# A change to a kernel

A Trainium2 kernel in Tile. Each change is traced through the code before it is run; then its result is given, and at the end why.

## The inputs

From the reference program:

~~~python
D_MODEL = 1024
BATCH = 1
SEQ = 1024
DEPTH = 1
N_MEM = 256
D_MIX = D_MODEL
ML_HEADS = 4
ML_DH = D_MIX // 2 // ML_HEADS
ML_W = ML_HEADS * ML_DH
ML_CHUNK = 64
CONV_W = 4
FX_HEADS = 8
FX_DH = (D_MIX - ML_W) // FX_HEADS
FX_W = FX_HEADS * FX_DH
Q_BLOCK = 128
X_HEADS = 4
X_DH = D_MODEL // X_HEADS
D_FF = 4 * D_MODEL
EPS = 1e-6
IN_SIZES = (2 * ML_W, ML_W, ML_W, ML_HEADS, ML_HEADS, FX_W, FX_W, FX_W, FX_HEADS)
IN_COLS = 4 * ML_W + 2 * ML_HEADS + 3 * FX_W + FX_HEADS
kernel_name = "hymba_mlstm_fox_hybrid"
_drawn_inputs = setup_inputs
def setup_inputs(seed: int = 0) -> dict:
    key = jax.random.key(seed)
    ks = jax.random.split(key, 24)
    f32 = jnp.float32
    def w(k, shape, fan_in):
        return jax.random.normal(k, shape, f32) * (fan_in ** -0.5)
    def gain(k, shape):
        return 1.0 + 0.1 * jax.random.normal(k, shape, f32)
    def small(k, shape):
        return 0.01 * jax.random.normal(k, shape, f32)
    return {
        "x": jax.random.normal(ks[0], (BATCH, SEQ, D_MODEL), f32),
        "mem": jax.random.normal(ks[1], (BATCH, N_MEM, D_MODEL), f32),
        "ln1": gain(ks[2], (DEPTH, D_MODEL)),
        "w_in": w(ks[3], (DEPTH, D_MODEL, IN_COLS), D_MODEL),
        "ml_conv_w": w(ks[4], (DEPTH, CONV_W, 2 * ML_W), CONV_W),
        "ml_conv_b": small(ks[5], (DEPTH, 2 * ML_W)),
        "ml_b_i": small(ks[6], (DEPTH, ML_HEADS)),
        "ml_b_f": 3.0 + 0.1 * jax.random.normal(ks[7], (DEPTH, ML_HEADS), f32),
        "ml_norm": gain(ks[8], (DEPTH, ML_W)),
        "fx_b_f": 3.0 + 0.1 * jax.random.normal(ks[9], (DEPTH, FX_HEADS), f32),
        "w_out": w(ks[10], (DEPTH, D_MIX, D_MODEL), D_MIX),
        "ln_x": gain(ks[11], (DEPTH, D_MODEL)),
        "ln_mem": gain(ks[12], (DEPTH, D_MODEL)),
        "w_xq": w(ks[13], (DEPTH, D_MODEL, D_MODEL), D_MODEL),
        "w_xkv": w(ks[14], (DEPTH, D_MODEL, 2 * D_MODEL), D_MODEL),
        "w_xo": w(ks[15], (DEPTH, D_MODEL, D_MODEL), D_MODEL),
        "ln2": gain(ks[16], (DEPTH, D_MODEL)),
        "w_ff1": w(ks[17], (DEPTH, D_MODEL, D_FF), D_MODEL),
        "w_ff2": w(ks[18], (DEPTH, D_FF, D_MODEL), D_FF),
        "ln_f": gain(ks[19], (D_MODEL,)),
    }
def setup_inputs(seed=0):
    import zlib
    import numpy as np
    out = dict(_drawn_inputs(seed))
    spreads = {}
    factors = {'ml_conv_b': 8.0,
     'ml_b_i': 64.0,
     'ml_b_f': 30.192,
     'fx_b_f': 31.696,
     'ln_x': 5.23,
     'ln_mem': 3.704}
    for name, (base, spread) in spreads.items():
        noise = np.random.default_rng([zlib.crc32(name.encode()), seed]).standard_normal(out[name].shape)
        drawn = base * np.exp(spread * noise) if base else spread * noise
        out[name] = __import__('jax').numpy.asarray(drawn.astype(out[name].dtype))
    for name, factor in factors.items():
        out[name] = (out[name] * factor).astype(out[name].dtype)
    return out
~~~

## The kernel

This version passes the check below. Parts that the changes do not touch are left out, as marked.

~~~python
from contextlib import ExitStack, contextmanager
import numpy as np
import concourse.bass as bass
import concourse.tile as tile
from concourse import mybir
from concourse._compat import with_exitstack
F32 = mybir.dt.float32
F32R = mybir.dt.float32r
AF = mybir.ActivationFunctionType
ALU = mybir.AluOpType
PSUM = bass.MemoryType.PSUM
DRAM = bass.MemoryType.DRAM
COMPUTE = (mybir.EngineType.PE, mybir.EngineType.Activation, mybir.EngineType.DVE, mybir.EngineType.Pool)
P = 128
T = 1024
TH = 512
D = 1024
KT = D // P
NM = 256
MLH = 4
FXH = 8
FXD = 64
XH = 4
DFF = 4096
KX = 1
CA, CB = {0: (2, 2), 1: (1, 2), 2: (1, 4)}[KX]
EPS = 1e-6
BIG = 1e30
def log1p_poly(degree=11):
    n = 400
    t = np.cos(np.pi * (np.arange(n) + 0.5) / n)
    x = (t + 1) / 2
    c = np.polynomial.chebyshev.Chebyshev.fit(x, np.log1p(x) / x, degree - 1, domain=[0, 1])
    return [float(v) for v in c.convert(kind=np.polynomial.Polynomial).coef[::-1]]
@with_exitstack
def hybrid_layer(ctx: ExitStack, tc: tile.TileContext, a: dict, out: bass.AP):
    nc = tc.nc
    v, s, g = nc.vector, nc.scalar, nc.gpsimd
    pool = ctx.enter_context(tc.tile_pool(name="sb", bufs=1))
    psum = ctx.enter_context(tc.tile_pool(name="ps", bufs=1, space=PSUM))
    dram = ctx.enter_context(tc.tile_pool(name="dr", bufs=1, space=DRAM))
    count = [0]
    def name(tag):
        count[0] += 1
        return f"{tag}_{count[0]}"
    def sb(tag, shape, bufs, dt=F32):
        return pool.tile(shape, dt, tag=tag, name=name(tag), bufs=bufs)
    def act(dt=F32R):
        return sb("act", [P, 8, TH], 7, dt)
    def quarters(dt=F32):
        t = act(dt).rearrange("p (i a) b -> p i (a b)", i=4)
        return [t[:, i] for i in range(4)]
    BUFS = dict(a=1, b=2, c=2, d=2, e=2, f=2, p=2, y=1)
    def w4(shape=(P, 1024), dt=F32):
        t = sb("w4", [P, 1024], 5, dt)[: shape[0]]
        return t.rearrange("p (a b) -> p a b", b=shape[2]) if len(shape) == 3 else t
    def z4():
        return sb("z4", [P, T + 3], 2)
# ... lines 59 to 65 stand in the diff
    def sc():
        return ps_tile("sc")
    def tp():
        return ps_tile("tp")
    def ov_():
        return ps_tile("ov")
    turn = [0]
    banks = ["mm", "tp", "m2", "tp"]
    def mm():
        tag = banks[turn[0] % len(banks)]
        turn[0] += 1
        return ps_tile(tag)
    def const(n, shape, dt=F32):
        return pool.tile(shape, dt, tag=n, name=n, bufs=1)
    load = nc.sync.dma_start
    ones = const("ones", [P, 1])
    g.memset(ones, 1.0)
    ident = const("ident", [P, P])
    g.memset(ident, 1.0)
    g.affine_select(out=ident, in_=ident, pattern=[[-1, P]], compare_op=ALU.is_equal, fill=0.0, base=0, channel_multiplier=1)
    BF16 = mybir.dt.bfloat16
    causal = const("causal", [P, TH], BF16)
    g.memset(causal, 0.0)
    g.affine_select(out=causal, in_=causal, pattern=[[-1, TH]], compare_op=ALU.is_ge, fill=-BIG, base=TH - P, channel_multiplier=1)
    half = const("half", [P, 8])
    g.memset(half, -0.5)
    vec = const("vec", [P, a["vec"].shape[1]])
    busy = ov_()
    for _ in range(15):
        nc.tensor.matmul(busy[:, :P], ident, ident, start=True, stop=True)
    def split(hi, lo, src, scale=None):
        if scale is None:
            s.activation(hi, src, AF.Copy)
            return v.tensor_tensor(out=lo, in0=src, in1=hi.bitcast(F32), op=ALU.subtract)
        else:
            s.activation(hi, src, AF.Copy, scale=scale)
            return v.scalar_tensor_tensor(out=lo, in0=src, scalar=scale, in1=hi.bitcast(F32), op0=ALU.mult, op1=ALU.subtract)
    spare = {}
    last_of = {}
    @contextmanager
    def in_order(engines=COMPUTE):
        traced = nc.cur_bb.bb.instructions
        last = traced[-1]
        yield
        start = next(k for k in reversed(range(len(traced))) if traced[k] is last) + 1
        for i in traced[start:]:
            if i.engine not in engines:
                continue
# ... lines 114 to 121 left out
    def rotate(*tags):
        spare[tags] = spare.get(tags, -1) + 1
        return w2(tags[spare[tags] % len(tags)])
    def weights(src, n=1024):
        return weight_parts(weight_load(src, n))
    def weight_load(src, n=1024):
        raw = sb("wr", [P, 1024], 2)[:, :n]
        load(raw, src)
        return raw
    def weight_parts(raw):
        n = raw.shape[1]
        hi = sb("wh", [P, 1024], 3, F32R)[:, :n]
        lo = sb("wl", [P, 1024], 3, F32R)[:, :n]
        split(hi, lo, raw)
        return hi, lo
    def mm3(ps, w, x, first, last, more=False):
        nc.tensor.matmul(ps, w[1], x[0], start=first, stop=False, skip_group_check=more)
        nc.tensor.matmul(ps, w[0], x[1], start=False, stop=False, skip_group_check=more)
        nc.tensor.matmul(ps, w[0], x[0], start=False, stop=last, skip_group_check=more)
    def both(pair, f):
        return f(pair[0]), f(pair[1])
    def rsqrt_cols(out_, sums, scale, n, over=None):
        var = col("var", n)
        if over is None:
            v.tensor_scalar(out=var, in0=sums, scalar1=scale, scalar2=EPS, op0=ALU.mult, op1=ALU.add)
        else:
            e = col("t", n)
            v.scalar_tensor_tensor(out=e, in0=over, scalar=EPS, in1=over, op0=ALU.mult, op1=ALU.mult)
            v.scalar_tensor_tensor(out=var, in0=sums, scalar=scale, in1=e, op0=ALU.mult, op1=ALU.add)
        y = col("y", n)
        g.tensor_tensor(out=y, in0=var, in1=half[:, :n], op=ALU.pow)
        t = col("t", n)
# ... lines 154 to 156 left out
    def spread(ps, cols, n):
        for t in range(n):
            nc.tensor.matmul(ps[:, t * P : (t + 1) * P], cols[:, t : t + 1].broadcast_to([P, P]), ident, start=True, stop=True)
    def sum_cols(ps, src, n):
        for t in range(n):
            nc.tensor.matmul(ps[:, t : t + 1], src[:, t * P : (t + 1) * P], ones, start=True, stop=True)
    def square_sum(acc, x, first, by=s, add=v):
        sq = acc if first else w2("c")[:, : x.shape[-1]]
        if by is s:
            s.activation(sq, x, AF.Square)
        else:
            by.tensor_tensor(out=sq, in0=x, in1=x, op=ALU.mult)
        if not first:
            add.tensor_tensor(out=acc, in0=sq, in1=acc, op=ALU.add)
    def rsqrt_sums(acc, r, nt, parts=1, bank=None, over=None):
        ps = (bank or ov_)()
        for t in range(nt):
            for e in range(parts):
                at = (e * nt + t) * P
                nc.tensor.matmul(ps[:, t : t + 1], acc[:, at : at + P], ones, start=e == 0, stop=e == parts - 1)
        rsqrt_cols(r, ps[:, :nt], 1.0 / D, nt, over)
    def rsqrt_row(acc, r, nt, parts=1, bank=None, over=None):
        rsqrt_sums(acc, r, nt, parts, bank, over)
        rb = (bank or ov_)()
        spread(rb, r, nt)
        return rb[:, : nt * P]
    rowd = dram.tile([4, T], F32, name="rowd")
    def to_row(dst, cols, n, at, bank=None):
        ps = (bank or ov_)()
        nc.tensor.transpose(ps[:n, :P], cols, ident)
        s.activation(dst[:n, :P], ps[:n, :P], AF.Copy)
        load(at.rearrange("o (t q) -> (o t) q", t=n), dst[:n, :P])
        w = min(dst.shape[1], n * P)
        return load(dst, at[:, :w].broadcast_to([P, w]))
    row = const("row", [P, T])
    rcol = const("rcol", [P, 8])
    def proj(w, x, tiles, kn=KT, order=None, into=None):
        wv = both(w, lambda t: t.rearrange("p (k c) -> p k c", k=kn))
        for half, n in order or [(hf, n) for n in range(tiles) for hf in range(2)]:
            ps = mm() if into is None else into
            for k in range(kn):
                mm3(ps, both(wv, lambda t: t[:, k, n * P : (n + 1) * P]), both(x[half], lambda t: t[:, k]), k == 0, k == kn - 1)
            yield n, half, ps
    VEC = {}
    at = 0
    for n_, w_ in (("ln1", 8), ("ln_x", 8), ("ln_mem", 8), ("ln2", 8), ("ln_f", 8), ("conv_w", 32), ("conv_b", 8), ("ml_norm", 4), ("b_i", 1), ("b_f", 1)):
        VEC[n_] = at
        at += w_
    load(vec, a["vec"])
    kxd = dram.tile([XH, P, 2, 2, NM], F32, name="kxd")
    vxd = dram.tile([XH, P, 2, 2, NM], F32, name="vxd")
    hmd = dram.tile([P, 2, KT, NM], F32, name="hmd")
    rcol_m = const("rcol_m", [P, 2])
    def mem_prepare():
        acc = w2("b")
        for i in range(KT // 2):
            raw = w2("ffde"[i])
            load(raw.rearrange("p (k c) -> p k c", k=2), a["mem"][:, 2 * i : 2 * i + 2])
            traced = len(nc.cur_bb.bb.instructions)
            square_sum(acc, raw, i == 0)
            hi = w2("p", dt=F32R)
            for e in range(2):
                c = slice(e * NM, e * NM + NM)
                gain = vec[:, VEC["ln_mem"] + 2 * i + e :][:, 0:1]
                split(hi[:, c], raw[:, c].bitcast(F32R), raw[:, c], gain)
# ... lines 222 to 229 left out
            for p_, t in enumerate((hi.bitcast(F32), raw)):
                load(hmd[:, p_, 2 * i : 2 * i + 2], t.rearrange("p (k c) -> p k c", k=2))
        rsqrt_sums(acc, rcol_m, 2, 2)
# ... lines 233 to 239 left out
    def mv_sink(t, c, ps):
        o = mv[c][:, t].rearrange("p (h e c) -> p h e c", h=2, e=2)
        split(o[:, :, 0], o[:, :, 1], ps.rearrange("p (h c) -> p h c", h=2), rcol[:, t : t + 1])
# ... lines 243 to 247 left out
    raws = [sb("wr", [P, 1024], 2) for _ in range(2)]
# ... lines 249 to 260 left out
    ws = [(sb("wh", [P, 1024], 3, F32R), sb("wl", [P, 1024], 3, F32R)) for _ in range(2)] + [(w4(dt=F32R), z4()[:, :1024].bitcast(F32R))]
    ws = [both(w, lambda z: z[:, : n * WV].rearrange("p (k c) -> p k c", k=n)) for w, n in zip(ws, (3, 3, 2))]
    tiles = [[ps_tile(t)[:, :WV] for t in ts] for ts in (("mm", "tp", "m2", "tp"), ("sc", "sc", "sc"))]
    def cut_x(hf, k):
        split(h[hf][0][:, k], h[hf][1][:, k], xs[hf][k], vec[:, VEC["ln1"] + k :][:, 0:1])
# ... lines 266 to 269 left out
    def cut_w(k):
        w = both(ws[k // 3], lambda z: z[:, k % 3, :256])
        split(*w, raws[k // 4][:, k % 4 * 256 : k % 4 * 256 + 256])
    def cut_gates(i):
        w = both(ws[i], lambda z: z[:, :, 256:])
        split(*w, wg_raw[:, 3 * i : min(3 * i + 3, KT)])
    wide = [w4() for _ in range(3)]
    pairs_ = lambda hf, k: (xa, xb)[hf][:, k - 1 : k + 1].rearrange("p a b -> p (a b)")
    def square_to(t, hf, k):
        s.activation(t, pairs_(hf, k), AF.Square)
# ... lines 280 to 282 left out
    GW = 12
    z, e, q, lf = (small[:, i:j].rearrange("p (t c) -> p t c", c=c) for i, j, c in ((0, 128, GC), (128, 224, GW), (224, 320, GW), (320, 416, GW)))
    def first_sink(hf, t):
        ps = tiles[hf][t]
# ... lines 287 to 300 left out
        cut_x(1, 0)
        add_to(wide[0], wide[2])
        cut_x(1, 1)
        add_to(wide[0], wide[1])
        for k in range(2, 6):
            cut_x(1, k)
        for k in range(KT):
            if k in (2, 3):
                cut_x(1, k + 4)
            if k == 2:
                square_to(wide[1], 1, 1)
            if k == 4:
                square_to(wide[2], 1, 3)
            first_values(1, k, range(3))
            if k == 1:
                rsqrt_sums(wide[0], rcol[:, 0:4], 4, 2)
            if 2 < k < 7:
                first_sink(0, k - 3)
            if k == 6:
                add_to(wide[1], wide[2])
                square_to(wide[0], 1, 5)
        square_to(wide[2], 1, 7)
        add_to(wide[1], wide[0])
        last_sum = add_to(wide[1], wide[2])
    tiles[1].append(ps_tile("mm")[:, :WV])
    for k in range(KT):
        first_values(1, k, (3,))
    rsqrt_sums(wide[1], rcol[:, 4:8], 4, 2)
    for t in range(4):
        first_sink(1, t)
    last_evicted = next(i for i in reversed(nc.cur_bb.bb.instructions) if i.engine == mybir.EngineType.Activation)
    def row_first():
        to_row(row, rcol, 8, rowd[0:1])
    ps = ov_()
    for to, n_, b in ((0, 4, "b_i"), (4, GW, "b_f")):
        nc.tensor.matmul(ps[:, to : to + n_], vec[:, VEC[b] : VEC[b] + 1].broadcast_to([P, P]), ident[:, 0:n_], start=True, stop=True)
    v.tensor_tensor(out=z, in0=z, in1=ps[:, :GC].rearrange("p (o c) -> p o c", o=1).broadcast_to([P, 8, GC]), op=ALU.add)
    zf = z[:, :, 4:]
    s.activation(e, zf, AF.Abs)
    s.activation(e, e, AF.Exp, scale=-1.0)
    poly = log1p_poly()
    v.tensor_scalar(out=q, in0=e, scalar1=poly[0], scalar2=poly[1], op0=ALU.mult, op1=ALU.add)
    v.tensor_tensor(out=q, in0=q, in1=e, op=ALU.mult)
    for c in poly[2:]:
        v.scalar_tensor_tensor(out=q, in0=q, scalar=c, in1=e, op0=ALU.add, op1=ALU.mult)
    v.scalar_tensor_tensor(out=lf, in0=zf, scalar=0.0, in1=q, op0=ALU.min, op1=ALU.subtract)
    steps, cum, rel, run = (t[:GW] for t in quarters())
    on = w4((GW, T))
# ... lines 349 to 355 stand in the diff
        for hf in range(2):
            ps = mm()
            for j in range(4):
                nc.tensor.transpose(ps[:GW, j * P : (j + 1) * P], lf[:, 4 * hf + j], ident)
            s.activation(steps[:, hf * TH : hf * TH + TH], ps[:GW], AF.Copy)
        for hf in range(2):
            ips.append(mm())
            for j in range(4):
                nc.tensor.transpose(ips[hf][:MLH, j * P : (j + 1) * P], z[:, 4 * hf + j, 0:MLH], ident)
        v.tensor_tensor_scan(out=cum, data0=on, data1=steps, initial=0.0, op0=ALU.mult, op1=ALU.add)
        for hf in range(2):
            c = slice(hf * TH, hf * TH + TH)
            v.tensor_tensor(out=rel[0:MLH, c], in0=ips[hf][:MLH], in1=cum[0:MLH, c], op=ALU.subtract)
        v.tensor_tensor_scan(out=run[0:MLH], data0=rel[0:MLH], data1=rel[0:MLH], initial=0.0, op0=ALU.max, op1=ALU.max)
        top = steps
        v.tensor_tensor(out=top[0:MLH], in0=cum[0:MLH], in1=run[0:MLH], op=ALU.add)
# ... lines 372 to 383 stand in the diff
            for p_ in range(2):
                load(decay[sign, p_], cut[p_].bitcast(F32))
    def token_major(w_src, sink, cs=(0, 1), between={}):
        for c in cs:
            ws = [both(weights(w_src[c, i]), lambda t: t.rearrange("p (k c) -> p k c", k=4)) for i in range(2)]
            for t in range(8):
                if t in between:
                    between[t]()
                hf, tt = divmod(t, 4)
                ps = mm()[:, 0:256]
                for k in range(KT):
                    x = both(h[hf], lambda z: z[:, k, tt * P : (tt + 1) * P])
                    mm3(ps, x, both(ws[k // 4], lambda z: z[:, k % 4]), k == 0, k == KT - 1)
                sink(t, c, ps)
    def conv_silu(n, hi, lo):
        w = weights(a["w_in"][n])
        z = z4()
        g.memset(z[:, 0:3], 0.0)
        for _, hf, ps in proj(w, h, 1):
            v.tensor_tensor(out=z[:, 3 + hf * TH : 3 + hf * TH + TH], in0=ps, in1=row[:, hf * TH : hf * TH + TH], op=ALU.mult)
        y = z4()[:, :T]
        cw = VEC["conv_w"] + 4 * n
        v.tensor_scalar(out=y, in0=z[:, 0:T], scalar1=vec[:, cw : cw + 1], scalar2=vec[:, VEC["conv_b"] + n : VEC["conv_b"] + n + 1], op0=ALU.mult, op1=ALU.add)
        for j in range(1, 4):
            v.scalar_tensor_tensor(out=y, in0=z[:, j : j + T], scalar=vec[:, cw + j : cw + j + 1], in1=y, op0=ALU.mult, op1=ALU.add)
        t = z[:, 0:T]
        s.activation(t, y, AF.Tanh, scale=0.5)
        v.scalar_tensor_tensor(out=y, in0=t, scalar=1.0, in1=y, op0=ALU.add, op1=ALU.mult)
        split(hi, lo, y, 0.5)
# ... lines 413 to 447 stand in the diff
    def carry(hd, q, y, m1, c, n_):
        e = w2("c")
        load(e, rows[hd : hd + 1, TH:].broadcast_to([P, TH]))
        s.activation(e, e, AF.Exp, bias=m1)
        ps = mm()
        mm3(ps, c, both(q, lambda t: t[:, TH:]), True, True)
        num, den = w2("f"), w2("b")
        v.tensor_tensor(out=num, in0=ps, in1=e, op=ALU.mult)
        v.scalar_tensor_tensor(out=den, in0=y[:, TH:], scalar=n_, in1=e, op0=ALU.mult, op1=ALU.mult)
# ... lines 457 to 467 stand in the diff
            num = ov_()
            acc = den1 if hf else w2("b")
            last = 4 * hf + 3
            for j in range(4 * hf, last + 1):
                d0 = j - 4 * hf
                c0 = min(d0 * P, 256)
                sp = sc()
                ks = both(k, lambda z: z[:, j * P : (j + 1) * P])
                mm3(sp[:, c0:], ks, both(q, lambda z: z[:, hf * TH + c0 : hf * TH + TH]), True, True)
                wt = acc if j == 0 else w2("c")
                s.activation(wt[:, c0:], nmb[:, c0:], AF.Exp, bias=gcol[:, j, hd : hd + 1])
                n_ = d0 * P + P - c0
                g.affine_select(out=wt[:, c0 : c0 + n_], in_=wt[:, c0 : c0 + n_], pattern=[[1, n_]], compare_op=ALU.is_ge, fill=0.0, base=c0 - d0 * P, channel_multiplier=-1)
                v.scalar_tensor_tensor(out=wt[:, c0:], in0=sp[:, c0:], scalar=float(P) ** -0.5, in1=wt[:, c0:], op0=ALU.mult, op1=ALU.mult)
                wh, wl = w2("d", dt=F32R), w2("e", dt=F32R)
                split(wh[:, c0:], wl[:, c0:], wt[:, c0:])
                if j:
# ... lines 485 to 520 stand in the diff
            v.scalar_tensor_tensor(out=y, in0=og[:, hf * TH : hf * TH + TH], scalar=1.0, in1=y, op0=ALU.add, op1=ALU.mult)
            yh, yl = w2("y", dt=F32R), y.bitcast(F32R)
            split(yh, yl, y, 0.5)
            load(mix[hf, 0, :, hd], yh.bitcast(F32))
            load(mix[hf, 1, :, hd], yl.bitcast(F32))
    fqk = dram.tile([2, 2, 4, P, T], F32, name="fqk")
    def fx_project(which, n):
        w = weights(a["w_in"][12 + 4 * which + n])
        for _, hf, ps in proj(w, h, 1):
            lo = w2("p")
            v.scalar_tensor_tensor(out=lo, in0=ps, scalar=1.0 if which else FXD ** -0.5, in1=row[:, hf * TH : hf * TH + TH], op0=ALU.mult, op1=ALU.mult)
            hi = w2("p", dt=F32R)
            split(hi, lo.bitcast(F32R), lo)
            load(fqk[which, 0, n, :, hf * TH : hf * TH + TH], hi.bitcast(F32))
            load(fqk[which, 1, n, :, hf * TH : hf * TH + TH], lo)
    fvd = dram.tile([FXH, P, 8, 2 * FXD], F32, name="fvd")
    def fv_sink(t, c, ps):
        o = rotate("b", "p", "c").bitcast(F32R).rearrange("p (h e c) -> p h e c", h=4, e=2)
        split(o[:, :, 0], o[:, :, 1], ps.rearrange("p (h c) -> p h c", h=4), rcol[:, t : t + 1])
        load(fvd[4 * c : 4 * c + 4, :, t].rearrange("h p c -> p h c"), o.bitcast(F32).rearrange("p h e c -> p h (e c)"))
    closing = iter(())
    def ml_project(hd):
        qk = quarters(F32R) if hd % 2 else [w4(dt=F32R) for _ in range(4)]
        q, k = qk[:2], qk[2:]
        yk = conv_silu(MLH + hd, *k)
        next(closing, None)
        fx_project(0, hd)
        next(closing, None)
        state = carried(hd, yk)
        next(closing, None)
        yq = conv_silu(hd, *q)
        fx_project(1, hd)
        sums = carry(hd, q, yq, *state)
        og = w4()
        for _, hf, ps in proj(weights(a["w_in"][8 + hd]), h, 1):
            o = og[:, hf * TH : hf * TH + TH]
            v.tensor_tensor(out=o, in0=ps, in1=row[:, hf * TH : hf * TH + TH], op=ALU.mult)
            s.activation(o, o, AF.Tanh, scale=0.5)
        return q, k, og, *sums
    banks[:] = ["tp", "m2", "tp", "sc", "mm", "sc", "sc"]
    turn[0] = 0
    token_major(a["w_mv"], mv_sink, (1,), {2: row_first, 4: gate_rows})
    gate_cols()
    banks[:] = ["mm", "tp", "m2", "tp"]
    with tc.issue_after(last_sum.ins):
        mem_prepare()
    ready = ml_project(0)
    for hd in range(MLH):
        closing = ml_head(hd, *ready)
        next(closing)
        if hd < MLH - 1:
            ready = ml_project(hd + 1)
    row_m = row[:, :NM]
    to_row(row_m, rcol_m, 2, rowd[1:2, :NM])
# ... lines 575 to 582 left out
    def fx_load(hd):
# ... lines 584 to 589 left out
        for at_, i, sign in ((0, 2, 0), (32, 3, 1)):
            coming.append((hs[at_ : at_ + 2, i], decay[sign, :, MLH + hd, :]))
    def fx_step():
        if coming:
            dst, src = coming.pop(0)
            load(dst.bitcast(F32), src)
    class Tile:
        def __init__(self, hd, i, pt):
            self.hd, self.i, self.pt = hd, i, pt
            self.wid = (i + 1) * P
            self.parts = [(c0, min(c0 + TH, self.wid)) for c0 in range(0, self.wid, TH)]
            self.mxs, self.dens = col("mx", 2), col("den", 2)
            self.ps = []
        def score(self, e):
            qs, kh, qs2, kl = (stacks[self.hd % 2][:, i] for i in range(4))
            it = slice(self.i * P, self.wid)
            c0, c1 = self.parts[e]
            c2 = max(c1, c0 + 256)
            sp = sc()
            nc.tensor.matmul(sp[:, : c2 - c0], qs2[:, it], kl[:, c0:c2], start=True, stop=False)
            nc.tensor.matmul(sp[:, : c2 - c0], qs[:, it], kh[:, c0:c2], start=False, stop=True)
            self.ps.append(sp[:, : c1 - c0])
        def top(self, e):
            ps = self.ps[e]
            if e + 1 < len(self.parts):
                v.tensor_reduce(out=self.mxs[:, e : e + 1], in_=ps, axis=mybir.AxisListType.X, op=ALU.max, negate=True)
            else:
                v.tensor_tensor_reduce(
# ... lines 618 to 620 left out
                    scale=-1.0,
# ... lines 622 to 624 left out
                    accum_out=self.mxs[:, e : e + 1],
                )
        def exp(self, e):
            s.activation(self.pt[:, slice(*self.parts[e])], self.ps[e], AF.Exp, bias=self.mxs[:, e : e + 1], scale=1.0 if e + 1 < len(self.parts) else -1.0, accum_out=self.dens[:, e : e + 1])
            if e:
                s.activation(self.mxs[:, 0:1], self.mxs[:, 0:1], AF.Exp, bias=self.mxs[:, 1:2], scale=-1.0)
        def scale(self):
            den = self.dens[:, 0:1]
            if len(self.parts) > 1:
                v.scalar_tensor_tensor(out=den, in0=den, scalar=self.mxs[:, 0:1], in1=self.dens[:, 1:2], op0=ALU.mult, op1=ALU.add)
            v.reciprocal(den, den)
            for e, c in enumerate(self.parts):
                x = self.pt[:, slice(*c)]
                g.tensor_scalar(out=x, in0=x, scalar1=den, scalar2=self.mxs[:, 0:1] if e + 1 < len(self.parts) else 1.0, op0=ALU.mult, op1=ALU.mult)
    cut_turn = [0]
    class Values:
# ... lines 641 to 644 left out
        def turn(self):
            self.ps = tp()
            for d in range(self.d0, 4):
                nc.tensor.transpose(self.ps[:, d * P : (d + 1) * P], self.pts[d][:, self.j * P : (self.j + 1) * P], ident)
        def cut(self):
            c = slice(self.d0 * P, TH)
            cut_turn[0] += 1
            if cut_turn[0] % 3:
                self.p = w2("d", dt=F32R), w2("e", dt=F32R)
# ... lines 654 to 660 left out
            split(ph[:, c], pl[:, c], self.ps[:, c])
        def add(self):
            c0 = min(self.d0 * P, 256)
            for t in self.p[::-1]:
                nc.tensor.matmul(self.ov[:, c0:], self.fv[:, self.j], t[:, c0:], start=self.j == 0 and t is self.p[1], stop=self.last and t is self.p[0])
    om = {}
    def fx_close(hd, hf, ov):
        if hd % 2 == 0:
            om[hf] = w2("f")
        rng = slice(hd % 2 * FXD, hd % 2 * FXD + FXD)
        t = w2("c")
        s.activation(t[0:FXD], ov[FXD:], AF.Copy)
        v.tensor_tensor(out=om[hf][rng], in0=ov[0:FXD], in1=t[0:FXD], op=ALU.add)
    def fx_store(hd, hf):
        if hd == FXH - 1:
            t = w4(dt=F32R)
            mix_fx[hf].append((t[:, :TH], t[:, TH:]))
            split(*mix_fx[hf][-1], om[hf])
            return
        hi, lo = w2("y", dt=F32R), om[hf].bitcast(F32R)
        split(hi, lo, om[hf])
        def store():
            load(mix[hf, 0, :, MLH + hd // 2], hi.bitcast(F32))
            load(mix[hf, 1, :, MLH + hd // 2], lo.bitcast(F32))
        late.append(store)
    rooms = {}
    def score_parts():
        for hd in range(FXH):
            for hf in range(2):
# ... lines 690 to 695 left out
                for d in range(4):
                    x = Tile(hd, 4 * hf + d, rooms[hd, hf][d])
                    for e in range(len(x.parts)):
                        yield x, e
# ... lines 700 to 705 left out
    def value_steps():
        fvs = {0: fv_load(0)}
        for hd in range(FXH):
            if hd == FXH - 1:
                mix_fx_in()
            for hf in range(2):
                ov = ov_()
                for j in range(4 * hf + 4):
                    yield Values(hd, hf, j, rooms[hd, hf], fvs[hd], ov)
# ... lines 715 to 718 left out
    x1d = dram.tile([2, P, KT, TH], F32, name="x1d")
# ... lines 720 to 723 left out
    def key_unit(n):
        def run(ws):
            w = both(ws[0], lambda t: t.rearrange("p (k c) -> p k c", k=KT))
            ps = mm()
            for k in range(KT):
                mm3(ps[:, :NM], both(w, lambda t: t[:, k]), (hm[:, 0, k], hm[:, 1, k]), k == 0, k == KT - 1)
                yield 1.5, k == KT - 1, lambda: sink(ps)
        def sink(ps):
            t = rotate(*ROOM).rearrange("p (e c) -> p e c", e=2)
            v.tensor_tensor(out=t[:, 1], in0=ps[:, :NM], in1=row_m, op=ALU.mult)
            def store():
                split(t[:, 0].bitcast(F32R), t[:, 1].bitcast(F32R), t[:, 1])
# ... lines 736 to 738 left out
    def value_unit(hd):
        def run(ws):
            ws = [both(w, lambda t: t.rearrange("p (k c) -> p k c", k=4)) for w in ws]
            for t in range(2):
                ps = mm()[:, :NM]
                for k in range(KT):
                    x = (hm[:, 0, k, t * P : (t + 1) * P], hm[:, 1, k, t * P : (t + 1) * P])
                    mm3(ps, x, both(ws[k // 4], lambda z: z[:, k % 4]), k == 0, k == KT - 1)
                    yield 1.5, k == KT - 1, lambda: sink(t, ps)
        def sink(t, ps):
            o = rotate(*ROOM).bitcast(F32R).rearrange("p (e c) -> p e c", e=2)
            split(o[:, 0], o[:, 1], ps, rcol_m[:, t : t + 1])
# ... lines 751 to 753 left out
    def mix_in(hf):
        t = act().rearrange("p (e k) c -> p e k c", e=2)
        mixes[hf] = [(t[:, 0, k], t[:, 1, k]) for k in range(MLH)]
        for _ in range(KX):
            z = z4()[:, :T].bitcast(F32R).rearrange("p (e c) -> p e c", e=2)
            mixes[hf].append((z[:, 0], z[:, 1]))
        pieces.extend((mixes[hf][k][p_], mix[hf, p_, :, k]) for k in range(MLH + KX) for p_ in range(2))
    mix_fx = []
    def mix_fx_in():
        t = act().rearrange("p (h e k) c -> p h e k c", h=2, e=2)
        mix_fx.extend([(t[:, hf, 0, k], t[:, hf, 1, k]) for k in range(2)] for hf in range(2))
        pieces.extend((mix_fx[hf][k][p_], mix[hf, p_, :, MLH + KX + k]) for hf in range(2) for k in range(2) for p_ in range(2))
    def mix_step():
        if pieces:
            dst, src = pieces.pop(0)
            load(dst.bitcast(F32), src)
# ... lines 770 to 772 left out
    def out_unit(hf, n):
        def run(ws):
# ... lines 775 to 781 left out
            w = both(ws[0], lambda t: t.rearrange("p (k c) -> p k c", k=MLH + KX))
            ps = mm()
            for k in range(MLH + KX):
                mm3(ps, both(w, lambda t: t[:, k]), mixes[hf][k], k == 0, k == MLH + KX - 1)
                yield 3.0, k == MLH + KX - 1, lambda: sink(x, ps)
# ... lines 787 to 794 left out
    sources = [(u, src) for u, (srcs, _) in enumerate(units) for src in srcs]
    raws_, ages, cuts_, halves, last_raw = [], [], {}, [0], []
    now = [0, 0, False]
    def raw_load():
        n = len(raws_)
        if n < len(sources):
            src = sources[n][1]
            raw = sb("wr", [P, 1024], 2)[:, : src.shape[-1]]
            last_raw[:] = [load(raw, src)]
            raws_.append(raw)
            ages.append(now[1])
    def cut_half():
# ... lines 807 to 809 left out
        if e == 0:
            cuts_.setdefault(sources[n][0], []).append(tuple(sb(t, [P, 1024], 3, F32R)[:, :c] for t in ("wh", "wl")))
        hi, lo = cuts_[sources[n][0]][-1]
        c = slice(e * c // 2, (e + 1) * c // 2)
        s.activation(hi[:, c], raw[:, c], AF.Copy)
# ... lines 815 to 827 left out
    def filler():
        for u, (srcs, run) in enumerate(units):
# ... lines 830 to 834 left out
            while not now[2] and halves[0] < 2 * sum(w_ <= u for w_, _ in sources):
                yield None
            cut_for(u)
            yield from run(cuts_.pop(u))
    parts, steps_, fill = score_parts(), value_steps(), filler()
# ... lines 840 to 843 left out
    def slot(values, until):
        with in_order((*COMPUTE, mybir.EngineType.SP) if values or until else COMPUTE):
# ... lines 846 to 859 left out
            tops = scored[:]
            scored.clear()
            for t, e in tops:
                t.top(e)
# ... lines 864 to 871 left out
            topped[:] = tops
            for t, e in exps:
                t.exp(e)
            while exped:
                exped.pop(0).scale()
            exped.extend(t for t, e in exps if e == len(t.parts) - 1)
            fx_step()
            mix_step()
            part = next(parts, None)
# ... lines 881 to 888 left out
            while spent[0] < until:
                step = next(fill, None)
                if step is None:
# ... lines 892 to 931 left out
    x1_accs = [w2("b"), w2("b")]
    mix_done = []
    def full_sink(n, hf, ps):
# ... lines 935 to 940 left out
        split(hi[:, n], lo[:, n], t, vec[:, VEC["ln_x"] + n :][:, 0:1])
# ... lines 942 to 944 left out
    def row_second(hf):
        rsqrt_sums(x1_accs[hf], rcol[:, 4 * hf : 4 * hf + 4], 4)
        if hf:
            to_row(row, rcol, 8, rowd[2:3])
    for n0 in (0, 4):
        ws = [weights(a["w_out_b"][n0 // 2 + i], 6 * P) for i in range(2)]
        for hf in range(2):
# ... lines 952 to 961 left out
    def cross_head(hd, hf, oh, ol):
        q = []
        for kk in range(2):
            t = [rotate(*tags).bitcast(F32R) for tags in ((("b",), ("c",)), (("p",), ("a", "y")))[kk]]
            for _, _, ps in proj(weights(a["w_xq"][2 * hd + kk]), h2, 1, order=[(hf, 0)], into=ps_tile(("mm", "m2")[kk])):
                split(*t, ps, 1.0 / 16.0)
# ... lines 968 to 974 left out
        pts = [(w2("d", dt=F32R), w2("e", dt=F32R)) for _ in range(2)]
        pr = z4()[:, :T].rearrange("p (i c) -> p i c", i=4)
        den, rden, mxc = col("den", 4), col("rden", 4), col("mx", 4)
        sps = [sc().rearrange("p (i c) -> p i c", i=2) for _ in range(2)]
# ... lines 979 to 985 left out
        for i in range(4):
            s.activation(pr[:, i], sps[i // 2][:, i % 2], AF.Exp, bias=mxc[:, i : i + 1], scale=rcol[:, 4 * hf + i : 4 * hf + i + 1], accum_out=den[:, i : i + 1])
# ... lines 988 to 990 left out
        yield
        for m in range(2):
            ps = tp()
            for i in range(4):
                nc.tensor.transpose(ps[:, i * P : (i + 1) * P], pr[:, i, m * P : (m + 1) * P], ident)
            split(*pts[m], ps)
        for kk in range(2):
            n = 2 * hd + kk
            ov = ov_()
            for m in range(2):
                mm3(ov, both(vx_parts, lambda z: z[:, m, kk * P : (kk + 1) * P]), pts[m], m == 0, m == 1)
            split(oh[:, n], ol[:, n], ov)
    x2d = dram.tile([P, KT // 2, 2, 2, TH], F32, name="x2d")
    ys, free = [[], []], []
    def y_next(hf):
        if not free:
# ... lines 1007 to 1010 left out
            else:
                free.append(w2("def"[(n - 10) % 3]))
        ys[hf].append(free.pop(0))
    NB = 8
    ORDER = ("11", "t1", "t3", "t2", "21", "t4", "22")
    right = [dram.tile([7, P, 2, 2, TH], F32, name=f"right{b}") for b in range(NB - 1)]
    plain = dram.tile([4, P, 2, 2, TH], F32, name="plain")
    cycle = ("sc", "mm", "tp", "sc", "m2", "tp", "sc", "ov")
# ... lines 1019 to 1027 left out
    def raw_pair(p_, n0, n1):
        raws = [sb("wr", [P, 1024], 2) if p_ % 2 else z4()[:, :1024] for _ in range(2)]
# ... lines 1030 to 1034 left out
    def left_up(p_, group):
# ... lines 1036 to 1039 left out
        hi, lo = (sb(t, [P, 1024], 3, F32R) for t in ("wh", "wl"))
        split(hi, lo, (r1, r2, r1)[group])
        if group == 0:
            h22, l22 = (w2(t, dt=F32R) for t in ("bc" if p_ else "ay"))
            split(h22, l22, x22)
# ... lines 1045 to 1065 left out
    for at, (p_, i) in enumerate(jobs):
        if i in GROUP:
            first.setdefault((p_, GROUP[i]), at)
    prep = sorted(first, key=first.get)
    LEAD = 5
    def prepare(at):
        while prep and first[prep[0]] <= at + LEAD:
            left_up(*prep.pop(0))
    def cut_h(c, hf, ks=range(4)):
        k0 = 4 if c in ("21", "22", "t4") else 0
        for k in ks:
            ins = split(H[c][0][:, k], H[c][1][:, k], ys[hf][k0 + k])
        return ins
    accs = [w2("b") for _ in range(2)]
    inv = gcol.rearrange("p a b -> p (a b)")[:, :8]
    def xo_sink(n, hf, ps):
        t = rotate("p", "y", "a") if hf == 0 else w2("p")
# ... lines 1083 to 1088 left out
    def norm_factors(hf):
        ps = bank()
        sum_cols(ps[:, 0:4], accs[hf], 4)
# ... lines 1092 to 1096 left out
        for _, _, ps in proj(weights(a["w_xo"][n]), os_, 1, order=[(0, 0)]):
# ... lines 1098 to 1103 left out
    for hf in range(2):
        oh, ol = act(), act()
        for hd in range(XH):
            steps = cross_head(hd, hf, oh, ol)
            next(steps)
# ... lines 1109 to 1111 left out
            for _ in steps:
# ... lines 1113 to 1125 left out
        for _, _, ps in proj(w, os_, 1, order=[(1, 0)]):
# ... lines 1127 to 1131 left out
    parts = [[ys[hf][4 * i + k] for k in range(4)] for i in range(2) for hf in range(2)]
    def third(k):
        y12, y22 = parts[1][k], parts[3][k]
        sub(y12, y22, y12)
        cut_h("t3", 1, (k,))
    def fourth(k):
        y11, y21 = parts[0][k], parts[2][k]
# ... lines 1139 to 1141 left out
    def squared(x, y):
        s.activation(x, y, AF.Relu)
        s.activation(x, x, AF.Square)
    class Pair:
# ... lines 1146 to 1150 left out
        def run(self, i, l):
# ... lines 1152 to 1159 left out
            if i == 1:
                self.p1 = w2("p") if 1 < self.p_ < NP - 2 else row[:, TH * (self.p_ % 2) :][:, :TH]
                s.activation(self.p1, ps, AF.Copy)
            elif i == 2:
                u["11"] = rotate("a", "y") if self.p_ > 1 else w2("p")
# ... lines 1165 to 1169 left out
            elif i in (6, 3):
                if "12" not in u:
                    u["12"] = w2("f")
# ... lines 1173 to 1183 left out
    def put(dst, x):
        hi = rotate("d", "e").bitcast(F32R)
        split(hi, x.bitcast(F32R), x)
        load(dst[0], hi.bitcast(F32))
        load(dst[1], x)
    def put_right(b, k, pair):
# ... lines 1190 to 1196 left out
        def two():
# ... lines 1198 to 1205 left out
        return [one, two, lambda: put(to("t3"), u12), four, lambda: put(to("21"), u21), lambda: put(to("t2"), t[2]), lambda: put(to("t4"), t[4])]
# ... lines 1207 to 1209 left out
    after = [None]
    def left(src):
        q = sb("wr", [P, 1024], 2)
        after[0] = load(q, src)
# ... lines 1214 to 1220 left out
        split(hq, lq, q[:, 1:])
        hs, ls = (sb(t, [P, 1024], 3, F32R).rearrange("p (q c) -> p q c", q=4) for t in ("wh", "wl"))
        split(hs, ls, sums)
# ... lines 1224 to 1228 left out
    for at, (p_, i) in enumerate(jobs):
        prepare(at)
        for _ in range(2 if at < 2 else 1):
            if rest and at:
                rest.pop(0)()
        if at == 6:
            norm_factors(1)
        if at == 30:
            to_row(by_norms, inv, 8, rowd[3:4], bank)
        if at == len(jobs) - 3:
# ... lines 1239 to 1248 left out
    def rights(b, at):
        t = act()
        n = min(2, 7 - at)
        for e in range(n):
            load(t[:, 4 * e : 4 * e + 4].bitcast(F32), right[b][at + e].rearrange("p e k c -> p (e k) c"))
        return {SEVEN[at + e]: (t[:, 4 * e : 4 * e + 2], t[:, 4 * e + 2 : 4 * e + 4]) for e in range(n)}
# ... lines 1255 to 1260 left out
    def residual(m, at):
        i, hf = ((1, 1), (0, 1), (1, 0), (0, 0))[at]
        t = w2("b" if at == 0 else "c")
# ... lines 1264 to 1266 left out
        if at == 0:
            kept[m] = t
        elif at < 3:
# ... lines 1270 to 1272 left out
    steps = [(b, m) for b in range(NB - 1) for m in range(4)]
# ... lines 1274 to 1280 left out
        for i, hf in ((0, 1), (1, 0)):
            g.tensor_tensor(out=x[:, i, hf], in0=x[:, i, hf], in1=x[:, 1, 1], op=ALU.add)
    for at, (b, m) in enumerate(steps):
# ... lines 1284 to 1286 left out
        if at + 1 < len(steps):
            b1, m1 = steps[at + 1]
            lefts = left(a["w_ff2q"][b1, m1])
# ... lines 1290 to 1298 left out
        for i, of, y, op in ((1, 1, x22, ALU.add), (5, 5, x22, ALU.add), (7, 7, x22, ALU.add), (6, 6, x22, ALU.add), (2, 1, x11, ALU.add), (4, 5, x21, ALU.subtract), (3, 7, x12, ALU.subtract)):
# ... lines 1300 to 1306 left out
            if b == 0 and i in (1, 2, 4, 3):
                s.activation(y, ps, AF.Copy, scale=1.0 if op is ALU.add else -1.0)
# ... lines 1309 to 1319 left out
    def last_weights(i):
# ... lines 1321 to 1323 left out
        else:
            w[i] = w4(dt=F32R), w4(dt=F32R)
            split(*w[i], raw)
        w[i] = both(w[i], lambda t: t.rearrange("p (k c) -> p k c", k=4))
    def finish(acc, hf, c0, wid, parts):
        n = wid // P
        r, var, e, y_, t = (col(c, n) for c in ("r", "var", "den", "y", "t"))
        over = inv[:, 4 * hf + c0 // P :][:, :n]
        v.scalar_tensor_tensor(out=e, in0=over, scalar=EPS, in1=over, op0=ALU.mult, op1=ALU.mult)
        ps = bank()
        for i in range(n):
            for k in range(parts):
                nc.tensor.matmul(ps[:, i : i + 1], acc[:, k * wid + i * P :][:, :P], ones, start=k == 0, stop=k == parts - 1)
        v.scalar_tensor_tensor(out=var, in0=ps[:, :n], scalar=1.0 / D, in1=e, op0=ALU.mult, op1=ALU.add)
        g.tensor_tensor(out=y_, in0=var, in1=half[:, :n], op=ALU.pow)
        yield
# ... lines 1340 to 1342 left out
        yield
        rb = bank()[:, :wid]
        spread(rb, r, n)
        rb = rb.rearrange("p (o c) -> p o c", o=1).broadcast_to([P, 2, wid])
        yield
        for k in range(0, KT, 2):
            y = x2[k // 4][:, k // 2 % 2, :, hf, c0 : c0 + wid]
            v.tensor_tensor(out=y, in0=y, in1=rb, op=ALU.mult)
            load(out[:, k : k + 2, hf * TH + c0 : hf * TH + c0 + wid], y)
            yield
    def last_part(hf, c0, c1, ending):
        wid = c1 - c0
        parts = 1 if wid == TH else 2
        acc = w2("b")
        for n in range(KT):
# ... lines 1358 to 1360 left out
            for k in range(4):
                mm3(ps, both(w[n // 2], lambda t: t[:, k, (n % 2) * P : (n % 2 + 1) * P]), both(us[k], lambda t: t[:, hf * TH + c0 : hf * TH + c1]), k == 0, k == 3)
            y = x2[n // 4][:, n // 2 % 2, n % 2, hf, c0:c1]
            v.tensor_tensor(out=y, in0=ps, in1=y, op=ALU.add)
            if n == KT - 1 and parts == 2:
                s.activation(acc[:, wid:], y, AF.Square)
            else:
                square_sum(acc[:, :wid], y, n == 0, add=v if parts == 1 else g)
            s.activation(y, y, AF.Copy, scale=vec[:, VEC["ln_f"] + n :][:, 0:1])
            if n:
                next(ending, None)
        return finish(acc, hf, c0, wid, parts)
    ending = last_part(0, 0, TH, iter(()))
    with in_order():
        for c0 in (0, 256):
            ending = last_part(1, c0, c0 + 256, ending)
        for _ in ending:
            pass
def _layout(i):
    f = lambda n: np.asarray(i[n])
    fm = lambda x: np.ascontiguousarray(x.T.reshape(8, 128, -1).transpose(1, 0, 2))
    vc = lambda x: x.reshape(-1, 128).T
# ... lines 1383 to 1396 left out
    return {
# ... lines 1398 to 1404 left out
        "w_out_a": stat(f("w_out")[0][: 128 * (MLH + KX)], 128 * CA),
        "w_out_b": stat(f("w_out")[0][128 * (MLH + KX) :], 128 * CB),
# ... lines 1407 to 1414 left out
def kernel(**inputs):
# ... lines 1416 to 1420 left out
    out = nc.dram_tensor("out", [P, KT, T], F32, kind="ExternalOutput").ap()
# ... lines 1422 to 1425 left out
    return np.ascontiguousarray(y.transpose(2, 1, 0)).reshape(1, T, D)
~~~

## The check

Each version is built for the chip and then run in the instruction-level simulator with its race detector on. The run must end, and the outputs must be finite and agree with the reference within bounds. A version can fail by a data race, a semaphore race, a deadlock, NaN or inf, wrong values, a read of memory that it has not written, or a refusal by the build. The simulator fills memory that was never written with NaN and refuses most reads of bytes that still belong to an earlier tile. Tile gives a tile its slot at its first write; tiles of one tag take their slots in the order in which the code first writes them, while other ready work may be reordered; a deadlock over slots is found when the kernel is built.

## Change 1, to the kernel above

~~~diff
--- before.py
+++ after.py
@@ -59,7 +59,7 @@
     def w2(tag, n=512, dt=F32, p=P):
         return sb("r_" + tag, [P, 512], BUFS[tag], dt)[:p, :n]
     def col(tag, n=1, bufs=3):
-        return sb("c_" + tag, [P, 8], bufs)[:, :n]
+        return sb("c_" + tag, [P, max(n, 8)], bufs)[:, :n]
     PBUFS = dict(sc=3, mm=1, m2=1, tp=2, ov=1)
     def ps_tile(tag):
         return psum.tile([P, 512], F32, tag=tag, name=name(tag), bufs=PBUFS[tag])
@@ -349,7 +349,10 @@
     g.memset(on, 1.0)
     rows = dram.tile([MLH, T], F32, name="rows")
     gcol = const("gcol", [P, 8, MLH])
-    emc = const("emc", [P, 8, MLH])
+    emc = const("emc", [P, MLH, 8])
+    rels = dram.tile([MLH, TH], F32, name="rels")
+    tops = dram.tile([MLH, T], F32, name="tops")
+    along = lambda x: x.rearrange("h (p i) -> p h i", i=8)
     decay = dram.tile([2, 2, GW, T], F32, name="decay")
     def gate_rows():
         ips = []
@@ -372,12 +375,16 @@
         neg = on
         v.tensor_scalar(out=neg[0:MLH], in0=run[0:MLH], scalar1=-1.0, scalar2=None, op0=ALU.mult)
         load(rows, neg[0:MLH])
+        load(rels, rel[0:MLH, :TH])
+        load(tops, top[0:MLH])
+        load(emc, along(tops))
     def gate_cols():
-        for dst, src in ((gcol, rel), (emc, steps)):
-            tps = ov_()
-            for j in range(8):
-                nc.tensor.transpose(tps[:, j * MLH : (j + 1) * MLH], src[0:MLH, j * P : (j + 1) * P], ident[:MLH, :MLH])
-            s.activation(dst.rearrange("p a b -> p (a b)"), tps[:, : 8 * MLH], AF.Copy if dst is gcol else AF.Exp, scale=1.0 if dst is gcol else -1.0)
+        tps = ov_()
+        for j in range(8):
+            nc.tensor.transpose(tps[:, j * MLH : (j + 1) * MLH], rel[0:MLH, j * P : (j + 1) * P], ident[:MLH, :MLH])
+        s.activation(gcol.rearrange("p a b -> p (a b)"), tps[:, : 8 * MLH], AF.Copy)
+        flat = emc.rearrange("p a b -> p (a b)")
+        s.activation(flat, flat, AF.Exp, scale=-1.0)
         cut = (w4(dt=F32R)[:GW], w4(dt=F32R)[:GW])
         for sign in range(2):
             split(cut[0], cut[1], cum, 1.0 - 2.0 * sign)
@@ -413,35 +420,28 @@
         return y
     def carried(hd, y):
         cols = col("m", 8, 1)
-        m0, m1, n_, wc = (cols[:, i:j] for i, j in ((0, 1), (1, 2), (2, 3), (4, 8)))
+        m0, m1, n_ = (cols[:, i : i + 1] for i in range(3))
         load(m0, rows[hd : hd + 1, TH - 1 : TH].broadcast_to([P, 1]))
-        s.activation(wc, gcol[:, 0:4, hd], AF.Exp, bias=m0)
-        v.tensor_scalar(out=wc, in0=wc, scalar1=0.5 * float(P) ** -0.5, scalar2=None, op0=ALU.mult)
+        yw = w2("c")
+        load(yw, rels[hd : hd + 1].broadcast_to([P, TH]))
+        s.activation(yw, yw, AF.Exp, bias=m0)
+        v.tensor_tensor_reduce(out=yw, in0=y[:, :TH], in1=yw, scale=0.5 * float(P) ** -0.5, scalar=0.0, op0=ALU.mult, op1=ALU.add, accum_out=n_)
         kt = mm() if hd else sc()
         turn[0] += hd == 0
         for j in range(4):
-            nc.tensor.transpose(kt[:, j * P : (j + 1) * P], y[:, j * P : (j + 1) * P], ident)
-        kw = w2("c")
-        v.tensor_tensor(
-            out=kw.rearrange("p (j c) -> p j c", j=4),
-            in0=kt.rearrange("p (j c) -> p j c", j=4),
-            in1=wc.rearrange("p (j o) -> p j o", o=1).broadcast_to([P, 4, P]),
-            op=ALU.mult,
-        )
+            nc.tensor.transpose(kt[:, j * P : (j + 1) * P], yw[:, j * P : (j + 1) * P], ident)
         kh, kl = w2("d", dt=F32R), w2("e", dt=F32R)
-        split(kh, kl, kw)
+        split(kh, kl, kt)
         ps = mm()
         for j in range(4):
             for t in (kl, kh):
                 nc.tensor.matmul(ps[:, 0:256], t[:, j * P : (j + 1) * P], mv_of(hd, j), start=j == 0 and t is kl, stop=j == 3 and t is kh)
-        for j in range(4):
-            nc.tensor.matmul(ps[:, 256:257], kw[:, j * P : (j + 1) * P], ones, start=j == 0, stop=j == 3, skip_group_check=True)
         c32 = w2("c", P)
         s.activation(c32, ps[:, P : 2 * P], AF.Copy)
         v.tensor_tensor(out=c32, in0=ps[:, 0:P], in1=c32, op=ALU.add)
         c2 = w2("p", 2 * P, F32R)
         hi, lo = c2[:, 0:P], c2[:, P:]
-        v.tensor_scalar(out=n_, in0=ps[:, 256:257], scalar1=0.5, scalar2=None, op0=ALU.mult)
+        v.tensor_scalar(out=n_, in0=n_, scalar1=0.5, scalar2=None, op0=ALU.mult)
         v.tensor_scalar(out=m1, in0=m0, scalar1=-1.0, scalar2=None, op0=ALU.mult)
         split(hi, lo, c32)
         return m1, (hi, lo), n_
@@ -457,11 +457,12 @@
         return num, den
     mix = dram.tile([2, 2, P, KT, TH], F32, name="mix")
     facd = dram.tile([MLH, T], F32, name="facd")
+    sumd = dram.tile([MLH, 2, T], F32, name="sumd")
+    pick = const("pick", [P, 4], F32R)
+    v.tensor_copy(pick, ident[:, 0:1].broadcast_to([P, 4]))
     def ml_head(hd, q, k, og, num1, den1):
         fac = col("fac", 8)
         nums = []
-        dens = col("dens", 8)
-        sqs = col("sqs", 8)
         for hf in range(2):
             nmb = w2("a")
             load(nmb, rows[hd : hd + 1, hf * TH : hf * TH + TH].broadcast_to([P, TH]))
@@ -485,36 +486,44 @@
                     g.tensor_tensor(out=acc[:, c0:], in0=wt[:, c0:], in1=acc[:, c0:], op=ALU.add)
                 vj = mv_of(hd, j)
                 mm3(num[:, c0:], (vj[:, :P], vj[:, P:]), (wh[:, c0:], wl[:, c0:]), d0 == 0, j == last)
-            sq = w2("c")
+            sh, sl = w2("d", dt=F32R), w2("e", dt=F32R)
+            split(sh, sl, acc)
             if hf:
                 nsb = num1
                 v.tensor_tensor(out=nsb, in0=num, in1=nsb, op=ALU.add)
-                s.activation(sq, nsb, AF.Square)
+                src = nsb
             else:
                 nsb = w2("f")
                 s.activation(nsb, num, AF.Copy)
-                s.activation(sq, num, AF.Square)
-            ps = sc()
-            sum_cols(ps[:, 0:4], acc, 4)
-            sum_cols(ps[:, 4:8], sq, 4)
-            s.activation(dens[:, 4 * hf : 4 * hf + 4], ps[:, 0:4], AF.Abs)
-            v.tensor_copy(sqs[:, 4 * hf : 4 * hf + 4], ps[:, 4:8])
+                src = num
+            sq, qh, ql = w2("c"), w2("d", dt=F32R), w2("e", dt=F32R)
+            s.activation(sq, src, AF.Square)
+            split(qh, ql, sq)
+            ps = sc()[:2]
+            for e, parts in enumerate(((sl, sh), (ql, qh))):
+                for x in parts:
+                    nc.tensor.matmul(ps, pick[:, 2 * e : 2 * e + 2], x, start=x is sl, stop=x is qh)
+            two = w2("y", p=2)
+            s.activation(two, ps, AF.Copy)
+            load(sumd[hd, :, hf * TH : hf * TH + TH], two)
             nums.append(nsb)
-        v.tensor_tensor(out=dens, in0=dens, in1=emc[:, :, hd], op=ALU.max)
+        both_ = col("dens", 16).rearrange("p (e i) -> p e i", e=2)
+        load(both_, along(sumd[hd]))
+        dens, sqs = both_[:, 0], both_[:, 1]
+        yield
+        s.activation(dens, dens, AF.Abs)
+        v.tensor_tensor(out=dens, in0=dens, in1=emc[:, hd], op=ALU.max)
         rd = col("rd", 8)
         v.reciprocal(rd, dens)
         v.tensor_tensor(out=sqs, in0=sqs, in1=rd, op=ALU.mult)
         v.tensor_tensor(out=sqs, in0=sqs, in1=rd, op=ALU.mult)
         rsqrt_cols(fac, sqs, 1.0 / P, 8)
         v.tensor_tensor(out=fac, in0=fac, in1=rd, op=ALU.mult)
-        yield
+        at = facd[hd : hd + 1]
+        load(along(at)[:, 0], fac)
         for hf in range(2):
             fb = w2("a")
-            at = facd[hd : hd + 1]
-            if hf == 0:
-                to_row(fb, fac, 8, at, sc)
-            else:
-                load(fb, at[:, TH:].broadcast_to([P, TH]))
+            load(fb, at[:, hf * TH : hf * TH + TH].broadcast_to([P, TH]))
             yield
             y = nums[hf]
             v.scalar_tensor_tensor(out=y, in0=y, scalar=vec[:, VEC["ml_norm"] + hd : VEC["ml_norm"] + hd + 1], in1=fb, op0=ALU.mult, op1=ALU.mult)
~~~

### Trace

1. Hunks in order.
- `col`: width becomes `max(n, 8)`; only `col("dens", 16)` grows.
- `emc` becomes [128, 4, 8]; new DRAM tiles `rels` [4, 512], `tops` [4, 1024]; new view `along`.
- `gate_rows`: three DMAs, `rel` to `rels`, `top` to `tops`, `along(tops)` to `emc`.
- `gate_cols`: the `steps` transposes go; Exp runs in place on `emc`.
- `carried`: `wc` and `kw` go; `yw` (tag c) is loaded from `rels`, passed through Exp and `tensor_tensor_reduce` with `accum_out=n_`; the transposes read `yw`; `split` reads PSUM `kt`; the column-256 matmuls go.
- New DRAM `sumd` [4, 2, 1024] and const `pick` [128, 4], F32R.
- `ml_head`: two splits (tags d, e), four matmuls into `sc()[:2]`, `two` (tag y), `both_` (tag dens), an earlier `yield`, `to_row` replaced by two kinds of DMA.

2. `along`. With `i=8`, `(p i)` over 1024 gives p = 128, and token t = 8p + i. `emc[p, h, i]` = `tops[h, 8p+i]`; `both_[p, e, i]` = `sumd[hd, e, 8p+i]`; `along(at)[:, 0]` writes `fac[p, i]` to `facd[hd, 8p+i]`. All three use one order, so `fb` comes back in token order. DRAM runs are 8 floats, the last dim contiguous, and the SBUF side takes partitions from dim 0. Shapes agree.

3. `emc` writers. `top = steps` rows 0:4 are written by `tensor_tensor(out=top[0:MLH], ...)` just above the new loads. `gate_rows` runs at t = 4 of `token_major`, `gate_cols()` after it. `flat` gets exp(-top), as the old `AF.Exp, scale=-1.0` gave. All 32 columns are written by the DMA before the Exp reads them.

4. `carried` arithmetic. `yw[c, t]` = exp(rel[hd, t] + m0) for t in 0:512, the old `wc` laid along the free axis. The reduce writes y·yw·0.5·128^-0.5 and sums over tokens into `n_`, one value per channel partition. The old `ps[:, 256:257]` was `kw.T @ ones`, also per channel. `scalar=0.0` seeds it; the 0.5 factor follows in place. The transposes turn `yw` into the old `kw`. `split(kh, kl, kt)` reads PSUM on ScalarE, then on VectorE with one PSUM input, and the second waits on the first through `hi`. The count of `mm()` calls is unchanged. The values match.

5. Does `pick` separate the two sums? The write is `v.tensor_copy(pick, ident[:, 0:1].broadcast_to([P, 4]))`. Column 0 of `ident` is 1 on partition 0 and 0 on partitions 1 to 127. So `pick[p, c]` = 1 for p = 0 in all four columns, and 0 elsewhere. The Trainium skill, TensorE: Matmul & The Clock Gate, gives the matmul as `lhsT.T @ rhs`, contracting over partitions. Each matmul then yields `ps[m, n]` = Σp `pick[p, 2e+m]`·`x[p, n]` = `x[0, n]` for both m = 0 and m = 1.
Trips: `sl` (start) writes sl[0, n]; `sh` adds sh[0, n]; `ql` and `qh` (stop) add sq[0, n]. Both rows end as acc[0, n] + sq[0, n].
The old code had `sum_cols(ps[:, 0:4], acc, 4)` and `sum_cols(ps[:, 4:8], sq, 4)`: sums over all 128 partitions, kept apart. Those need `pick` columns (1,0,0,1) on every partition. No other line writes `pick`. Hence `dens` and `sqs` both hold one wrong quantity.

6. Following it. For hd = 0, hf = 0, token 0: `acc[0, 0]` is the true denominator, since the mask zeroes keys 1 to 127, but sq[0, 0] is added, and `sqs` lacks 127 channels. For token 300, `acc` rows 1 to 127 are all dropped. The final factor is about 1/sqrt(mean of squares), so it is built from one channel's square plus a signed term instead of 128 squares: wrong by a large factor in every head.

7. Finite or not? `acc` holds `sp`·128^-0.5·`wt`, a signed q·k score times a positive weight. `dens` is passed through `AF.Abs` and max; `sqs` is not. Before, `sqs` was a sum of squares, never negative. Now `sqs` = acc[0, n] + num[0, n]². `ml_b_f` is about 3·30 = 90, so log-forget is near 0 and weights do not decay; acc[0, n] sums keys 0, 128, 256, 384, each of either sign, with q and k outputs of silu, partly negative. For token 0, with score s and value v, `sqs` = s + s²v², negative whenever s < 0 and |s|v² < 1. Over 4 heads × 1024 tokens many entries are negative. In hf = 1, `den1` row 0 is y[0]·`n_`·e plus scores, also signed.
Then `var` = sqs·rd²/128 + 1e-6. With |sqs| near 0.1 and `dens` = max(|sqs|, emc) of order 1 or less, the negative term is near 1e-3, far above EPS. `g.tensor_tensor(out=y, in0=var, in1=half[:, :n], op=ALU.pow)` raises a negative number to -0.5, which is NaN. It passes to `fac`, `facd`, `fb`, `y`, `mix`. The refinement lines 154 to 156 are left out; they follow the pow.

8. Written bytes. `acc` for hf = 0 is written over 0:512 at j = 0 (c0 = 0); `den1` is written whole by `carry`. `sumd[hd]` gets both halves before `load(both_, ...)`. `facd[hd]` is written whole before either `fb` load. Each read has its writer, and Tile orders the DRAM tiles.

9. Slots, tags d and e (2 each). Order per half: `wh`/`wl` four times, `sh`/`sl`, `qh`/`ql`. `sh` and `qh` are live together, two slots. `sh` needs the j = last-1 `wh` free, read by its `mm3`; `qh` needs the last `wh` free, read by the final `mm3`, which `sq` awaits anyway. No cycle.

10. Tags c, y, dens. `sq` follows the last `wt`, released by its split and add. In `carried`, `yw` is released by the transposes and `c32` takes the other slot. `two` (1 slot) is released by its DMA; the previous `yh` was stored during `ml_project`, with no dependence on `two`. `both_` lives across one `yield` with 3 slots. These rotate freely.

11. Yields. Three remain; `next(closing)` runs to the first, and three `next(closing, None)` finish the head. The moved `rsqrt_cols` now runs after `conv_silu`, which uses no `col` tags. The lines that drain the last head are left out.

12. Legality. The matmul has an F32R stationary [128, 2], F32R moving [128, 512], output at partition 0, one bank, one start. `pick` is written as F32R by VectorE, as `lo` is in `split`. The Trainium skill does not say whether a two-column float32r stationary is refused. The added SBUF is about 100 bytes a partition; the total cannot be formed.

13. Weighing. Steps 8 to 11 show no race, unwritten read or slot cycle. Step 5 is certain on every schedule: the sums are wrong. Step 7 shows that the wrong `sqs` is signed and reaches `pow` in head 0, before any output is compared, so NaN should be met ahead of the value mismatch. A build refusal is a smaller possibility. The forecast is NaN.

Verdict before the run: it produces NaN or inf (chance of passing: 3 in 100).

### Result

The version produced NaN or inf.

~~~text
NonfiniteError: c_y_197_1487 has 54 nan elements, 5.2734375%
~~~

## Trying a fix

Steps 5 to 7 found it. The `c_y` tile in the message is the `pow` output `y` of `rsqrt_cols`: 54 of 128·8 = 1024 elements is 5.2734375%. `pick` needs columns 1, 0, 0, 1 on every partition, so each sum covers 128 partitions and stays apart.

~~~diff
--- before.py
+++ after.py
@@ -460,5 +460,6 @@
     sumd = dram.tile([MLH, 2, T], F32, name="sumd")
     pick = const("pick", [P, 4], F32R)
-    v.tensor_copy(pick, ident[:, 0:1].broadcast_to([P, 4]))
+    v.tensor_copy(pick, ones[:, 0:1].broadcast_to([P, 4]))
+    v.tensor_scalar(out=pick[:, 1:3], in0=half[:, 0:2], scalar1=0.5, scalar2=None, op0=ALU.add)
     def ml_head(hd, q, k, og, num1, den1):
         fac = col("fac", 8)
~~~

Row 0 of `ps` now receives only `sl` and `sh`, row 1 only `ql` and `qh`, each summed over 128 partitions. `sqs` is again a sum of squares, so `pow` gets a positive input. The two writes of `pick` overlap and are ordered by Tile; 1.0 and 0.0 are exact in F32R. No tile is added. The remaining risk is a later fault in the new DRAM paths that the NaN hid, which the trace's other steps make small. Chance of passing: 88 in 100.

The patched version passed the check.

The pass confirms that `pick` was the fault and that the two-column F32R stationary gives sums within the bounds; it does not prove behaviour on a chip, where the patched version was not run. The patch cures the fault and gives up no part of the change: it adds one small VectorE write before the first head. The printed lines show no second selector to mend.

## Why change 1 failed

A matmul computes `lhsT.T @ rhs`, as the Trainium skill's TensorE: Matmul & The Clock Gate states, so a selector decides both which partitions are summed and which output row gets the sum. Before the change `sum_cols` used `ones` as the moving operand and wrote the two sums to separate columns, so neither could mix with the other.

A chip would be harmed too (not run): the sums are wrong by the code's arithmetic.

The trace in hindsight. Steps 5 and 7 decided it and hold: step 5 derived the one-partition `pick` and the needed columns (1,0,0,1), and step 7 followed the signed `sqs` to the pow. Step 12's "about 100 bytes a partition" counts the wider `dens` tiles and `pick` but misses that `col("sqs", 8)` is removed; in the printed lines that frees the 96 bytes that `dens` gains, so only `pick`, 16 bytes before padding, is added.

Step 7's sizes for `sqs` and `dens` were estimates. Step 13's "head 0" is likely, as the message names no head. Steps 7 and 11 noted left-out lines and did not depend on them.

Step 12's doubts close for the build, which accepted the two-column float32r stationary and the added SBUF. The patched version keeps the lines of steps 8 to 11, and its run met no race, unwritten read or slot deadlock.

To carry over. When several partition sums are folded into one matmul group through a small selector operand, write the selector out by partition and column and compute `lhsT.T @ rhs` for each output row. Then check that whatever feeds a pow of -0.5 is still positive.
